# A change to a kernel

A Trainium2 kernel in Tile for eight cores. Each change is traced through the code before it is run; then its result is given, and at the end why.

## The inputs

From the reference program:

~~~python
D_MODEL = 1024
BATCH = 1
SEQ = 256
DEPTH = 2
N_MIXERS = 2
S5_GROUP = 16
S5_GROUPS = D_MODEL // S5_GROUP
S5_STATE = 64
HEAD_DIM = 64
N_HEADS = D_MODEL // HEAD_DIM
D_ATTN = N_HEADS * HEAD_DIM
DILATED_PAIRS = ((128, 1), (512, 4), (2048, 16))
N_DIL_GROUPS = len(DILATED_PAIRS)
ATTN_BLOCK = 128
N_BUCKETS = 32
MAX_DISTANCE = 2048
D_FF = ((8 * D_MODEL // 3 + 127) // 128) * 128
N_EXPERTS = 8
TOP_K = 2
D_FF_EXPERT = 7 * D_MODEL // 2
N_S5_LAYERS = (DEPTH + 1) // 2
N_ATTN_LAYERS = DEPTH // 2
DEEPNORM_ALPHA = (2 * DEPTH) ** 0.25
DEEPNORM_BETA = (8 * DEPTH) ** -0.25
LN_EPS = 1e-5
NEG_INF = -1e30
kernel_name = 'hybrid_s5_dilated_attn_moe_deepnorm'
~~~

The reference program's inputs, by name, type and shape, before any split over the cores:

~~~text
x: bfloat16 [1, 256, 1024]
s5_w_in: bfloat16 [1, 1024, 1024]
s5_a_re: bfloat16 [1, 64, 64]
s5_a_im: bfloat16 [1, 64, 64]
s5_log_dt: bfloat16 [1, 64]
s5_b_re: bfloat16 [1, 64, 64, 16]
s5_b_im: bfloat16 [1, 64, 64, 16]
s5_c_re: bfloat16 [1, 64, 16, 64]
s5_c_im: bfloat16 [1, 64, 16, 64]
s5_d: bfloat16 [1, 1024]
s5_w_glu: bfloat16 [1, 1024, 2048]
attn_w_qkv: bfloat16 [1, 1024, 9216]
attn_w_o: bfloat16 [1, 1024, 1024]
rel_bias: bfloat16 [32, 16]
ffn_w1: bfloat16 [1, 1024, 2816]
ffn_w3: bfloat16 [1, 1024, 2816]
ffn_w2: bfloat16 [1, 2816, 1024]
moe_w_router: bfloat16 [1, 1024, 8]
moe_w1: bfloat16 [1, 8, 1024, 3584]
moe_w3: bfloat16 [1, 8, 1024, 3584]
moe_w2: bfloat16 [1, 8, 3584, 1024]
ln_g: bfloat16 [2, 2, 1024]
ln_b: bfloat16 [2, 2, 1024]
~~~

## The kernel

This version passes the check below. Parts that the changes do not touch are left out, as marked.

~~~python
import math
import numpy as np
import ml_dtypes
import concourse.bass as bass
from concourse import mybir
bf = mybir.dt.bfloat16
f32 = mybir.dt.float32
i32 = mybir.dt.int32
DepSync = mybir.DependencyClass.Sync
DepReason = mybir.DependencyReason.DATA
DependencyInfo = mybir.DependencyInfo
ACT = mybir.ActivationFunctionType
ALU = mybir.AluOpType
AX = mybir.AxisListType
ALPHA = 4 ** 0.25
EPS = 1e-5
NEG = -1e30
DIL = (1, 4, 16)
def input_shard_spec():
    A = ("core_a", "core_b", "hbm")
    B = ("core_a", "core_b")
    return {
# ... lines 23 to 41 left out
def _bucket(d):
    d = np.maximum(d, 0)
    large = 16 + (np.log(np.maximum(d, 1) / 16) / math.log(2048 / 16) * 16).astype(np.int64)
    large = np.minimum(large, 31)
    return np.where(d < 16, d, large).astype(np.int32)
def _consts():
    p = np.arange(128)
    ident = np.eye(128)
# ... lines 50 to 65 left out
def _onehot():
    m = np.arange(384)
    d = 255 - m
    oh = np.zeros((33, 3, 384))
    for g, dil in enumerate(DIL):
        ok = (d >= 0) & (d % dil == 0)
        if dil == 1:
            ok &= d <= 128
        b = _bucket(np.maximum(d, 0))
        oh[b[ok], g, m[ok]] = 1
        oh[32, g, ~ok] = NEG
    return oh.reshape(33, 1152).astype(ml_dtypes.bfloat16)
def kernel(tc, ins, outs):
    nc = tc.nc
    ET = mybir.EngineType
    G = [list(range(8))]
    V, SC, GP, PE = nc.vector, nc.scalar, nc.gpsimd, nc.tensor
    R1, R3, R2, RP, END = 0, 57344, 114688, 172032, 211456
    with tc.sbuf_pool(name="arena", bufs=1) as A, tc.psum_pool(name="ps", bufs=1) as PS, \
            tc.manual_schedule(engines={ET.SP, ET.PE, ET.Activation, ET.DVE}):
        off = {}
        class Region:
            def __init__(self, lo, hi):
                self.at, self.hi = lo, hi
            def __call__(self, shape, dt, name, n=1):
                off[name] = self.at
                size = (int(np.prod(shape[1:])) * (2 if dt == bf else 4) + 31) // 32 * 32
                out = []
                for i in range(n):
                    assert self.at + size <= self.hi, (name, self.at, size, self.hi)
                    out.append(A.tile(shape, dt, name="%s%d" % (name, i), offset=self.at))
                    self.at += size
                return out if n > 1 else out[0]
        def bank(name):
            return PS.tile([128, 512], f32, name=name, tag="a", bufs=3)
        def bbank(name):
            return PS.tile([128, 1024], bf, name=name, tag="a", bufs=3)
        def wide(name):
            return PS.tile([128, 1024], f32, name=name, tag="w", bufs=2)
        def exchange(dst, src, pat, kind):
            with tc.collective(replica_groups=G, shared_outs=[dst], sems=1) as cc:
                (r,) = cc.sems
                n = cc.remote_dma_broadcast_einops(dst, src, remote_sem=r, **{kind: pat})
                cc.wait_inc(r, n, acquire=[dst])
        def ag(dst, src):
            exchange(dst, src, "R p f -> S p R f", "repeat")
        def ag_rows(dst, src):
            exchange(dst, src, "R a b d -> S (R a) b d", "repeat")
        def a2a(dst, src):
            exchange(dst, src, "R p S c -> S p R c", "rearrange")
        chain = []
        def load(out, in_, depth=4):
            i = nc.sync.dma_start(out=out, in_=in_)
            if len(chain) >= depth:
                tc.add_manual_dep(i.ins, chain[-depth].ins.name, DependencyInfo(DepSync, DepReason))
            chain.append(i)
        def stt(out, a, s, b, op0=ALU.mult, op1=ALU.add):
            V.scalar_tensor_tensor(out, a, s, b, op0, op1)
        S1, S3, S2, SP_ = Region(R1, R3), Region(R3, R2), Region(R2, RP), Region(RP, END)
        pid_s = nc.sync.partition_id()
        pid_v = nc.vector.partition_id()
        a4 = S1([128, 2, 4], bf, "a4")
        l4 = S1([128, 4], bf, "l4")
        nc.sync.dma_start(out=a4[:, 1], in_=ins["s5_a_im"][0].rearrange("(j g) p -> (g p) j", j=4))
        ldv = ins["s5_log_dt"][0].rearrange("(j g) -> g j", j=4)
        for g in range(2):
            SC.dma_start(out=l4[g * 64:(g + 1) * 64], in_=ldv[g:g + 1, :].to_broadcast([64, 4]))
        SC.dma_start(out=a4[:, 0], in_=ins["s5_a_re"][0].rearrange("(j g) p -> (g p) j", j=4))
        xin = S1([128, 1024], bf, "xin", 2)
        for a in range(2):
            nc.sync.dma_start(out=xin[a][:], in_=ins["x"][0, a * 128:(a + 1) * 128])
        ctab = nc.inline_tensor(_consts(), name="ctab")
        ohtab = nc.inline_tensor(_onehot(), name="ohtab")
        cst = SP_([128, 872], bf, "cst")
        GP.dma_start(out=cst[:, 0:488], in_=ctab[:, 0:488])
        ident, iota = cst[:, 0:128], cst[:, 128:384]
        mskb = cst[:, 384:416].rearrange("p (j g) -> p j g", j=4)
        mskc = cst[:, 416:424]
        low8 = cst[:, 424:488].rearrange("p (e f) -> p e f", e=8)
        cst2 = cst[:, 488:872]
        anti, tri, eyes = cst[:, 488:616], cst[:, 616:744], cst[:, 744:872]
        bri = S1([128, 2, 4, 16], bf, "bri")
        cri = S1([128, 2, 64], bf, "cri")
        dsk = S1([128, 1], bf, "dsk")
        win = S3([128, 8, 128], bf, "win")
        for c, nm in enumerate(("re", "im")):
            nc.sync.dma_start(out=bri[:, c], in_=ins["s5_b_" + nm][0].rearrange("(j g) p c -> (g p) j c", j=4))
# ... lines 153 to 155 left out
        nc.sync.dma_start(out=dsk[:], in_=ins["s5_d"][0].rearrange("(p o) -> p o", o=1))
        lnrow = S1([64, 128], bf, "lnrow")
        rb = S1([33, 2], bf, "rb")
        oh = S1([33, 1152], bf, "oh")
        wr = SP_([128, 8, 8], bf, "wr")
        hpi = SP_([128, 1], f32, "hpi")
        epsv = SP_([128, 1], f32, "epsv")
        onesb = SP_([128, 128], bf, "onesb")
        onesm = SP_([128, 128], bf, "onesm")
        for t, val in ((hpi, math.pi / 2), (epsv, 0.0), (onesb, 1.0), (onesm, 1.0 / 1024), (rb, 1.0)):
            GP.memset(t[:], val)
        GP.dma_start(out=lnrow[0:32, :], in_=ins["ln_g"][:].rearrange("i j (k p) -> (i j k) p", p=128))
        GP.dma_start(out=lnrow[32:64, :], in_=ins["ln_b"][:].rearrange("i j (k p) -> (i j k) p", p=128))
        GP.dma_start(out=oh[:], in_=ohtab[:])
        GP.dma_start(out=rb[0:32, :], in_=ins["rel_bias"][:])
        GP.dma_start(out=cst2, in_=ctab[:, 488:872])
        GP.dma_start(out=wr[:], in_=ins["moe_w_router"][0].rearrange("(k p) e -> p k e", p=128))
        def warm(n):
            scratch = PS.tile([128, 512], f32, name="scratch", tag="d", bufs=1)
            for _ in range(n):
                PE.matmul(scratch[:, 0:384], ident, cst[:, 0:384], start=True, stop=True)
        MAGIC = 12582912.0
        T = lambda n: S1([128, 4], f32, n)
# ... lines 179 to 182 left out
        TB = S3([128, 4, 3, 256], bf, "TB")
# ... lines 184 to 187 left out
        BT = S3([128, 8, 128], bf, "BT")
        CT = S3([128, 4, 128], bf, "CT")
        CN = S3([128, 4, 128], bf, "CN")
# ... lines 191 to 196 left out
        def table_ops(j):
            return [lambda: V.tensor_scalar(rt[j][:], iota, fr[:, j:j + 1], None, ALU.mult),
                    lambda: V.tensor_scalar(rk[j][:], rt[j][:], MAGIC, -MAGIC, ALU.add, ALU.add),
                    lambda: V.tensor_sub(rt[j][:], rt[j][:], rk[j][:])]
        def table_act(j):
            SC.activation(rk[j][:], rt[j][:], ACT.Abs)
            SC.activation(TB[:, j, 2], rt[j][:], ACT.Sin, scale=2 * math.pi)
            SC.activation(TB[:, j, 1], rk[j][:], ACT.Sin, scale=-2 * math.pi, bias=hpi[:])
            SC.activation(TB[:, j, 0], rt[j][:], ACT.Sin, scale=-2 * math.pi)
        def window(j):
            t = TB[:, j, 0]
            return bass.AP(tensor=t.tensor, offset=t.offset, ap=[list(t.ap[0]), [256, 2], [256, 2], [1, 256]])
        def xhalf(a):
            px = bbank("px")
            for k in range(8):
                PE.transpose(px[:, k * 128:(k + 1) * 128], xin[a][:, k * 128:(k + 1) * 128], ident)
            SC.copy(xT[:, :, a * 128:(a + 1) * 128], px[:].rearrange("p (k t) -> p k t", k=8))
# ... lines 214 to 236 left out
        qo = [lambda: V.tensor_mul(s2[:], sh1[:], sh1[:]),
# ... lines 238 to 251 left out
              lambda: V.tensor_mul(b1[3][:], bri[:, 0], qib),
              lambda: V.tensor_sub(bb[:, 0], b1[0][:], b1[1][:]),
              lambda: V.tensor_add(bb[:, 1], b1[2][:], b1[3][:])]
        to[3]()
        for i in range(9):
# ... lines 257 to 260 left out
        for c in range(2):
            for eng, j0 in ((V, 0), (GP, 2)):
                eng.tensor_mul(bblk[:, c, j0:j0 + 2], bb[:, c, j0:j0 + 2].unsqueeze(2).to_broadcast([128, 2, 8, 16]),
                               mskb[:, j0:j0 + 2].unsqueeze(3).to_broadcast([128, 2, 8, 16]))
        for o in to[9:]:
            o()
        V.tensor_copy(dskf[:], dsk[:])
        V.tensor_scalar(dd[:], ident, dskf[:], None, ALU.mult)
        for c in range(2):
            GP.tensor_mul(cblk[:, c], cri[:, c].unsqueeze(1).to_broadcast([128, 8, 64]),
                          mskc.unsqueeze(2).to_broadcast([128, 8, 64]))
        pu = wide("pu")
        for k in range(8):
            PE.matmul(pu[:, 0:256], win[:, k], xT[:, k], start=(k == 0), stop=(k == 7))
        SC.copy(uT[:], pu[:, 0:256])
        table_act(1)
        pb1 = bbank("pb1")
        for i in range(8):
            PE.transpose(pb1[:, i * 128:(i + 1) * 128], bblk[:, i % 2, i // 2].rearrange("p g c -> p (g c)"), ident)
        for c in range(2):
            V.tensor_copy(BT[:, c * 4:c * 4 + 4].rearrange("p a b -> p (a b)"), pb1[:, c * 512:(c + 1) * 512])
        py = wide("py")
        bu = S3([128, 2, 256], bf, "bu", 4)
        M = S3([128, 2, 2, 256], bf, "M", 2)
        g_ = S3([128, 2, 256], bf, "g_", 4)
        P_ = S3([128, 2, 2, 256], bf, "P_", 4)
        def bu_mm(j):
            pj = bank("pj")
            PE.matmul(pj[:, 0:256], BT[:, 2 * j], uT[:], start=True, stop=True)
            PE.matmul(pj[:, 256:512], BT[:, 2 * j + 1], uT[:], start=True, stop=True)
            SC.copy(bu[j][:].rearrange("p a b -> p (a b)"), pj[:])
        pvs = {}
        def pre(j):
            V.tensor_mul(M[j % 2][:], window(j), bu[j][:].unsqueeze(1).to_broadcast([128, 2, 2, 256]))
            pvs[j] = bank("pv")
            for x_ in range(2):
                PE.matmul(pvs[j][:], ident, M[j % 2][:, :, x_], start=(x_ == 0), stop=(x_ == 1))
        def scan(j):
            mb_ = mag[:, j:j + 1].to_broadcast([128, 256])
            for o in range(2):
                V.tensor_tensor_scan(g_[j][:, o], mb_, pvs[j][:, o * 256:(o + 1) * 256], 0.0, ALU.mult, ALU.add)
        def post(j):
            (V if j >= 2 else GP).tensor_mul(P_[j][:], window(j), g_[j][:].unsqueeze(1).to_broadcast([128, 2, 2, 256]))
        def cmm(j):
            for o, w_ in ((0, CT), (1, CN)):
                for x_ in range(2):
                    PE.matmul(py[:, 0:256], w_[:, j], P_[j][:, o, x_], start=False, stop=(j == 3 and o == 1 and x_ == 1))
        bu_mm(0)
        bu_mm(1)
        pre(0)
        table_act(2)
        bu_mm(2)
        pre(1)
        scan(0)
        post(0)
        bu_mm(3)
        table_act(3)
        scan(1)
        post(1)
        pre(2)
        pre(3)
        pc1 = bbank("pc1")
        for i in range(8):
            PE.transpose(pc1[:, i * 128:(i + 1) * 128], cblk[:, i // 4, (i % 4) * 2:(i % 4) * 2 + 2].rearrange("p g c -> p (g c)"), ident)
        SC.copy(CT[:].rearrange("p b c -> p (b c)"), pc1[:, 0:512])
        SC.activation(CN[:].rearrange("p b c -> p (b c)"), pc1[:, 512:1024], ACT.Copy, scale=-1.0)
        SC.preload_act_table_set("gelu_apprx_tanh_and_others")
        PE.matmul(py[:, 0:256], dd[:], uT[:], start=True, stop=False)
        scan(2)
        post(2)
        cmm(0)
        cmm(1)
        scan(3)
        post(3)
        pt = bbank("pt_ln")
        PE.transpose(pt[:, 0:64], lnrow[:], ident[0:64, 0:64])
        lnf = SP_([128, 2, 4, 8], f32, "lnf")
        bv = S1([2, 1152], bf, "bv")
        pb = wide("pbias")
        pbs = (pb[0:2, 0:384], pb[0:2, 512:896], bank("pbc")[0:2, 0:384])
        for g in range(3):
            PE.matmul(pbs[g], rb[:], oh[:, g * 384:(g + 1) * 384], start=True, stop=True)
        SC.copy(lnf[:].rearrange("p a b c -> p (a b c)"), pt[:, 0:64])
        for g in range(3):
            SC.copy(bv[:, g * 384:(g + 1) * 384], pbs[g])
        cmm(2)
        cmm(3)
        gT = S3([128, 256], bf, "gT")
        SC.activation(gT[:], py[:, 0:256], ACT.Gelu_apprx_tanh)
        XT = SP_([128, 8, 256], bf, "XT", 2)
        gA = XT[0]
        ag(gA[:], gT[:])
        SC.preload_act_table_set("silu_and_others")
        res0 = SP_([128, 8, 32], bf, "res0")
        V.tensor_copy(res0[:], xT[:, :, bass.ds(pid_v * 32, 32)])
        bscr = nc.dram_tensor("bscr", [2, 3, 384], bf)
        bm = SP_([128, 6, 256], bf, "bm")
        wglu = S3([128, 8, 256], bf, "wglu")
        load(wglu[:], ins["s5_w_glu"][0].rearrange("(k p) c -> p k c", p=128))
        wqkv = S2([128, 8, 9, 128], bf, "wqkv")
        wo = S2([128, 1024], bf, "wo")
        qz = S2([128, 3, 2, 256], bf, "qz")
        kT = S2([128, 3, 256], bf, "kT")
        vz = S2([128, 2, 3, 2, 128], bf, "vz")
        pp = S2([128, 768], bf, "pp", 2)
        pT = S2([128, 6, 128], bf, "pT", 2)
        dg = S2([128, 128], bf, "dg", 2)
        oT = S2([128, 256], bf, "oT")
        assert S2.at <= R2 + 37376
        F2 = Region(R2 + 37376, RP)
        fw1 = F2([128, 8, 352], bf, "fw1")
        fw3 = F2([128, 8, 352], bf, "fw3")
        fw2 = F2([128, 3, 1024], bf, "fw2")
        hid = F2([128, 3, 256], bf, "hid")
        fsl = F2([128, 256], bf, "fsl")
        x2c = Region(R2 + 37376, RP)([128, 8, 256], bf, "x2c")
        for k in (0, 4):
            load(fw1[:, k:k + 4], ins["ffn_w1"][0, k * 128:(k + 4) * 128].rearrange("(k p) f -> p k f", p=128))
        for k in (0, 4):
            load(fw3[:, k:k + 4], ins["ffn_w3"][0, k * 128:(k + 4) * 128].rearrange("(k p) f -> p k f", p=128))
        load(fw2[:, 0:2], ins["ffn_w2"][0, 0:256].rearrange("(k p) f -> p k f", p=128))
        load(fw2[0:96, 2], ins["ffn_w2"][0, 256:352])
        wq = ins["attn_w_qkv"][0].rearrange("(k p) (i c) -> p k i c", p=128, i=9)
        for i in range(9):
            load(wqkv[:, :, i, :], wq[:, :, i, bass.ds(pid_s * 128, 128)])
            if i == 5:
                nc.sync.dma_start(out=bscr[:].rearrange("h g m -> h (g m)"), in_=bv[:])
        load(wo[:], ins["attn_w_o"][0])
        bsrc = bscr[0, 0]
        nc.sync.dma_start(out=bm[:], in_=bass.AP(tensor=bsrc.tensor, offset=bsrc.offset, ap=[[1, 128], [384, 6], [1, 256]]))
        w2 = {}
        def load_w2s(which):
            for i in which:
                w2[i] = Region(R2 + i * 7168, RP)([128, 7, 512], bf, "w2_%d_" % i)
                load_w2(i, w2[i])
        def load_w(w_, nm):
            for e in range(2):
                for k in range(8):
                    for c in range(2):
                        load(w_[e][k][:, c * 896:(c + 1) * 896], ins[nm][0, e, k * 128:(k + 1) * 128, c * 896:(c + 1) * 896])
        def load_w2(i, w):
            h, e, q = i // 4, i // 2 % 2, i % 2
            v = ins["moe_w2"][0, e, :, h * 512:(h + 1) * 512].rearrange("(f p) d -> p f d", p=128)
            for f0, f1 in ((0, 2), (2, 4), (4, 6), (6, 7)):
                load(w[:, f0:f1], v[:, q * 7 + f0:q * 7 + f1])
        W1R = Region(R1, R3)
        w1 = [W1R([128, 1792], bf, "w1_%d_" % e, 8) for e in range(2)]
        load_w(w1, "moe_w1")
        warm(10)
        vgs = S3([128, 8, 64], bf, "vgs")
        for i in range(2):
            pg = bank("pg")
            for k in range(8):
                PE.matmul(pg[:, 0:256], wglu[:, k, i * 128:(i + 1) * 128], gA[:, k], start=(k == 0), stop=(k == 7))
            (V.tensor_copy if i else SC.copy)(vgs[:, :, i * 32:(i + 1) * 32], pg[:, 0:256].rearrange("p (s t) -> p s t", s=8))
        vgr = S3([128, 8, 64], bf, "vgr")
        a2a(vgr[:], vgs[:])
        warm(20)
        th = S3([128, 4, 64], f32, "th")
        SC.activation(th[:], vgr[:, 4:8], ACT.Tanh, scale=0.5)
        SC.preload_act_table_set("natural_log_exp_and_others")
        sv = S3([128, 4, 64], f32, "sv")
        hb = S3([128, 8, 32], f32, "hb")
        V.tensor_scalar(hb[:].rearrange("p a t -> p (a t)"), vgr[:, 0:4].rearrange("p a c -> p (a c)"), 0.5, None, ALU.mult)
        stt(sv[:].rearrange("p a t -> p (a t)"), res0[:].rearrange("p a t -> p (a t)"), ALPHA, hb[:].rearrange("p a t -> p (a t)"))
        z = SP_([128, 8, 32], f32, "z")
        zc = SP_([128, 8, 32], f32, "zc")
        zz = SP_([128, 8, 64], bf, "zz")
        ob = SP_([128, 8, 32], bf, "ob", 2)
        rs = SP_([128, 3, 32], f32, "rs")
        V.tensor_mul(hb[:].rearrange("p a t -> p (a t)"), hb[:].rearrange("p a t -> p (a t)"), th[:].rearrange("p a t -> p (a t)"))
        V.tensor_add(z[:].rearrange("p a t -> p (a t)"), hb[:].rearrange("p a t -> p (a t)"), sv[:].rearrange("p a t -> p (a t)"))
        W3R = Region(R3, R2)
        w3 = [W3R([128, 1792], bf, "w3_%d_" % e, 8) for e in range(2)]
        load_w(w3, "moe_w3")
        res = SP_([128, 8, 32], f32, "res")
        def layer_norm(idx, o, wn=0):
            SC.activation(zz[:, :, 32:64], z[:], ACT.Square)
            V.tensor_copy(zz[:, :, 0:32], z[:])
            pm = bank("pm")
            for k in range(8):
                PE.matmul(pm[:, 0:64], onesm[:], zz[:, k], start=(k == 0), stop=(k == 7))
            warm(wn)
            SC.activation(rs[:, 0], pm[:, 0:32], ACT.Square)
            V.tensor_sub(zc[:], z[:], pm[:, 0:32].unsqueeze(1).to_broadcast([128, 8, 32]))
            stt(rs[:, 1], pm[:, 32:64], EPS, rs[:, 0], ALU.add, ALU.subtract)
            SC.activation(rs[:, 2], rs[:, 1], ACT.Ln, bias=epsv[:])
            SC.activation(rs[:, 2], rs[:, 2], ACT.Exp, scale=-0.5)
            V.tensor_mul(zc[:], zc[:], lnf[:, 0, idx].unsqueeze(2).to_broadcast([128, 8, 32]))
            V.tensor_mul(zc[:], zc[:], rs[:, 2].unsqueeze(1).to_broadcast([128, 8, 32]))
            V.tensor_add(o[:], zc[:], lnf[:, 1, idx].unsqueeze(2).to_broadcast([128, 8, 32]))
            if idx < 3:
                GP.tensor_add(res[:], zc[:], lnf[:, 1, idx].unsqueeze(2).to_broadcast([128, 8, 32]))
        flat = lambda t: t[:].rearrange("p k t -> p (k t)")
        layer_norm(0, ob[0], 30)
        x1T = XT[1]
        ag(x1T[:], flat(ob[0]))
        SC.preload_act_table_set("silu_and_others")
        def kslice(t, k):
            return t[:, :, k * 32:(k + 1) * 32]
        RED = SP_.at
        part = SP_([128, 8, 8, 32], bf, "part")
        got = SP_([128, 8, 256], bf, "got")
        def reduce_to_owner(mk, res):
            for kp in range(4):
                pk = bank("pk")
                for i in range(2):
                    mk(kp * 2 + i, pk[:, i * 256:(i + 1) * 256])
                (V.tensor_copy if kp % 2 else SC.copy)(
                    part[:, :, kp * 2:kp * 2 + 2, :], pk[:].rearrange("p (k s t) -> p s k t", k=2, s=8))
            a2a(got[:], part[:].rearrange("p s k t -> p s (k t)"))
            warm(14)
            pr = bank("pr")
            for s in range(8):
                PE.matmul(pr[:, 0:256], ident, got[:, s], start=(s == 0), stop=(s == 7))
            stt(flat(z), flat(res), ALPHA, pr[:, 0:256])
        for f in range(3):
            n = 128 if f < 2 else 96
            ph = bank("ph")
            for c, w_ in enumerate((fw1, fw3)):
                for k in range(8):
                    PE.matmul(ph[0:n, c * 256:(c + 1) * 256], w_[:, k, f * 128:f * 128 + n], kslice(x1T, k), start=(k == 0), stop=(k == 7))
            SC.activation(fsl[0:n], ph[0:n, 0:256], ACT.Silu)
            V.tensor_mul(hid[0:n, f], fsl[0:n], ph[0:n, 256:512])
        SC.preload_act_table_set("natural_log_exp_and_others")
        def ffn2(k, o):
            for f in range(3):
                n = 128 if f < 2 else 96
                PE.matmul(o, fw2[0:n, f, k * 128:(k + 1) * 128], hid[0:n, f], start=(f == 0), stop=(f == 2))
        reduce_to_owner(ffn2, res)
        layer_norm(1, ob[1], 30)
        x2T = XT[0]
        ag(x2T[:], flat(ob[1]))
        eye = SP_([128, 2, 8], f32, "eye")
        V.tensor_copy(eye[:].rearrange("p a b -> p (a b)"), eyes[:, bass.ds(pid_v * 16, 16)])
        GP.memset(qz[:], 0.0)
        GP.memset(vz[:], 0.0)
        V.tensor_copy(x2c[:].rearrange("p k (r t) -> p r k t", r=8), x2T[:].rearrange("p r (k t) -> p r k t", k=8))
        for g in range(3):
            pq = bank("pq")
            for c in range(2):
                for k in range(8):
                    PE.matmul(pq[:, c * 256:(c + 1) * 256], wqkv[:, k, g * 3 + c], kslice(x2T, k), start=(k == 0), stop=(k == 7))
            SC.activation(qz[0:64, g, 0], pq[0:64, 0:256], ACT.Copy, scale=0.125)
            SC.activation(qz[64:128, g, 1], pq[64:128, 0:256], ACT.Copy, scale=0.125)
            V.tensor_copy(kT[:, g], pq[:, 256:512])
        pp = pp + Region(R2 + 41472, R2 + 43008)([128, 384], bf, "ppb", 2)
        mx = SP_([128, 4], f32, "mx")
        sm = SP_([128, 4], f32, "sm")
        units = [(1, 0), (1, 1), (0, 0), (0, 1)]
        psc = {}
        for u, (qt, h) in enumerate(units):
            nk = 128 * (qt + 1)
            psc[u] = wide("psc") if qt else bank("psc")
            for g in range(3):
                o = psc[u][:, g * nk:(g + 1) * nk]
                PE.matmul(o, qz[:, g, h, qt * 128:(qt + 1) * 128], kT[:, g, 0:nk], start=True, stop=False)
                PE.matmul(o, anti, bm[:, h * 3 + g, 256 - nk:256], start=False, stop=True)
            V.tensor_reduce(mx[:, u:u + 1], psc[u][:, 0:3 * nk], AX.X, ALU.max, negate=True)
            SC.activation(pp[u][:, 0:3 * nk], psc[u][:, 0:3 * nk], ACT.Exp, bias=mx[:, u:u + 1], accum_out=sm[:, u:u + 1])
        for a in range(2):
            pvv = PS.tile([128, 512], f32, name="pvv", tag="d", bufs=1) if a == 0 else bank("pvv")
            for k in range(8):
                PE.matmul(pvv[:, 0:384], x2c[:, k, a * 128:(a + 1) * 128], wqkv[:, k, 2::3, :], start=(k == 0), stop=(k == 7))
            pv4 = pvv[:, 0:384].rearrange("p (g h c) -> p g h c", g=3, h=2)
            V.tensor_copy(vz[:, a, :, 0, 0:64], pv4[:, :, 0])
            V.tensor_copy(vz[:, a, :, 1, 64:128], pv4[:, :, 1])
        load_w2s((6, 7, 5))
        po = PS.tile([128, 512], f32, name="po", tag="d", bufs=1)
        def attend(u):
            qt, h = units[u]
            nk = 128 * (qt + 1)
            nb = 3 * (qt + 1)
            V.reciprocal(sm[:, u:u + 1], sm[:, u:u + 1])
            V.tensor_scalar(dg[u % 2][:], ident, sm[:, u:u + 1], None, ALU.mult)
            for b0 in range(0, nb, 3):
                ptp = bank("ptp")
                for b in range(3):
                    PE.matmul(ptp[:, b * 128:(b + 1) * 128], pp[u][:, (b0 + b) * 128:(b0 + b + 1) * 128], dg[u % 2][:], start=True, stop=True)
                (V.tensor_copy if b0 else SC.copy)(pT[u % 2][:, b0:b0 + 3].rearrange("p a b -> p (a b)"), ptp[:, 0:384])
        def pv(u):
            qt, h = units[u]
            nb = 3 * (qt + 1)
            for b in range(nb):
                g, kt = b // (qt + 1), b % (qt + 1)
                PE.matmul(po[:, qt * 128:(qt + 1) * 128], vz[:, kt, g, h], pT[u % 2][:, b], start=(h == 0 and b == 0), stop=(h == 1 and b == nb - 1))
        attend(0)
        attend(1)
        pv(0)
        attend(2)
        pv(1)
        attend(3)
        pv(2)
        pv(3)
        V.tensor_copy(oT[:], po[:, 0:256])
        def wo_mm(k, o):
            PE.matmul(o, wo[:, k * 128:(k + 1) * 128], oT[:], start=True, stop=True)
        reduce_to_owner(wo_mm, res)
        load_w2s((0, 1, 2, 3, 4))
        x3o = ob[0]
        layer_norm(2, x3o)
        SC.preload_act_table_set("silu_and_others")
        pl = bank("pl")
        for b in range(2):
            for k in range(8):
                PE.matmul(pl[0:16, b * 8:b * 8 + 8], x3o[:, k, b::2], wr[:, k], start=(k == 0), stop=(k == 7))
        lg = SP_([16, 2, 8], f32, "lg")
        t8 = SP_([16, 2, 8], f32, "t8")
        cmp_ = SP_([16, 2, 8, 8], f32, "cmp_")
        eq_ = SP_([16, 2, 8, 8], f32, "eq_")
        rk8 = SP_([16, 2, 8], f32, "rk8")
        gl = SP_([16, 2, 8], f32, "gl")
        s12 = SP_([16, 2], f32, "s12")
        V.tensor_copy(lg[:].rearrange("p b e -> p (b e)"), pl[0:16, 0:16])
        for b in range(2):
            V.max(t8[:, b], lg[:, b])
        V.tensor_add(s12[:], t8[:, :, 0], t8[:, :, 1])
        stt(gl[:], lg[:], 2.0, s12[:].unsqueeze(2).to_broadcast([16, 2, 8]), ALU.mult, ALU.subtract)
        SC.activation(gl[:], gl[:], ACT.Tanh, scale=0.5)
        oth = lg[:].unsqueeze(2).to_broadcast([16, 2, 8, 8])
        own = lg[:].unsqueeze(3).to_broadcast([16, 2, 8, 8])
        V.tensor_tensor(eq_[:], oth, own, ALU.is_equal)
        V.tensor_tensor(cmp_[:], oth, own, ALU.is_gt)
        V.tensor_mul(eq_[:], eq_[:], low8[0:16].unsqueeze(1).to_broadcast([16, 2, 8, 8]))
        V.tensor_add(cmp_[:], cmp_[:], eq_[:])
        V.tensor_reduce(rk8[:], cmp_[:], AX.X, ALU.add)
        V.tensor_scalar(rk8[:], rk8[:], 1.5, 0.5, ALU.is_lt, ALU.mult)
        gs = SP_([16, 2, 8], f32, "gs")
        stt(gs[:], gl[:], 1.0, rk8[:], ALU.add, ALU.mult)
        MP = Region(RED, SP_.hi)
        xg = MP([128, 2, 8, 256], bf, "xg")
        assert MP.at <= SP_.at
        gAll = SP_([128, 2, 8], f32, "gAll")
        xt3 = Region(off["XT"], off["XT"] + 4096)([16, 2, 1024], bf, "xt3")
        for b in range(2):
            px = bbank("px3")
            for k in range(8):
                PE.transpose(px[0:16, k * 128:(k + 1) * 128], x3o[:, k, b::2], ident)
            (V.tensor_copy if b else SC.copy)(xt3[:, b], px[0:16])
        x3 = SP_([128, 2, 1024], bf, "x3")
        print("SP", SP_.at, END)
        with tc.collective(replica_groups=G, shared_outs=[gAll[:], x3[:]], sems=2) as cc:
            rows = "R a b d -> S (R a) b d"
            n0 = cc.remote_dma_broadcast_einops(gAll[:], gs[:], remote_sem=cc.sems[0], repeat=rows)
            n1 = cc.remote_dma_broadcast_einops(x3[:], xt3[:], remote_sem=cc.sems[1], repeat=rows)
            cc.wait_inc(cc.sems[0], n0, acquire=[gAll[:]])
            cc.wait_inc(cc.sems[1], n1, acquire=[x3[:]])
        warm(20)
        mp = [bank("mp%d" % i) for i in range(3)]
        for i in range(3):
            V.memset(mp[i][:], 0.0)
        XR = Region(off["XT"], off["XT"] + 8192)
        act0 = XR([128, 14, 256], bf, "act0")
        act1 = Region(R1, R3)([128, 14, 256], bf, "act1")
        gm = SP_([128, 2, 2, 8], f32, "gm")
        gt = SP_([128, 2, 2], f32, "gt")
        for b in range(2):
            V.tensor_mul(gm[:, b], gAll[:, b].unsqueeze(1).to_broadcast([128, 2, 8]), eye[:])
        V.tensor_reduce(gt[:], gm[:], AX.X, ALU.add)
        sel = SP_([128, 2, 2], f32, "sel")
        selb = SP_([128, 2, 2], bf, "selb")
        V.tensor_scalar(selb[:], gt[:], 0.0, None, ALU.is_gt)
        V.tensor_scalar(sel[:], gt[:], 0.0, None, ALU.is_gt)
        ppos = wide("ppos")
        PE.matmul(ppos[:, 4:6], onesb[:], selb[:, 0], start=True, stop=False)
        PE.matmul(ppos[:, 4:6], onesb[:], selb[:, 1], start=False, stop=True)
        PE.matmul(ppos[:, 0:2], tri, selb[:, 0], start=True, stop=True)
        PE.matmul(ppos[:, 2:4], tri, selb[:, 1], start=True, stop=False)
        PE.matmul(ppos[:, 2:4], onesb[:], selb[:, 0], start=False, stop=True)
        cnt = SP_([1, 8], i32, "cnt")
        V.tensor_scalar(cnt[:, 0:2], ppos[0:1, 4:6], 1.0, None, ALU.max)
        pos = SP_([128, 2, 2], f32, "pos")
        V.tensor_copy(pos[:].rearrange("p a b -> p (a b)"), ppos[:, 0:4])
        S = Region(off["bm"], off["bm"] + 3072)([128, 2, 2, 256], bf, "S")
        Sg = SP_([128, 2, 2, 256], bf, "Sg")
        for e in range(2):
            for b in range(2):
                V.tensor_scalar(S[:, b, e], iota, pos[:, b, e:e + 1], sel[:, b, e:e + 1], ALU.is_equal, ALU.mult)
        def shapes(eng):
            out = []
            for i in range(2):
                n = eng.value_load(cnt[0:1, i:i + 1], min_val=1, max_val=256)
                big = (n - 1) // 128
                rows = []
                for j, shape in enumerate(([(1, n)], [(1, n), (256, 4)], [(1, big * 127 + 1)], [(1, big * 255 + 1)])):
                    r = eng.shape_register(3 + 4 * i + j)
                    eng.move_shape([r], [shape])
                    rows.append(r)
                out.append(rows)
            return out
        pn, an, vn = shapes(PE), shapes(SC), shapes(V)
        def dyn(ap, r):
            return ap.shape_from_register(r)
        for e in range(2):
            for kh in range(2):
                p_ = wide("pgx")
                for k4 in range(4):
                    k = kh * 4 + k4
                    for b in range(2):
                        PE.matmul(dyn(p_[:, k4 * 256:(k4 + 1) * 256], pn[e][0]), x3[:, b, k * 128:(k + 1) * 128], dyn(S[:, b, e], pn[e][0]), start=(b == 0), stop=(b == 1))
                dst = xg[:, e, kh * 4:kh * 4 + 4]
                src = p_[:].rearrange("p (k n) -> p k n", k=4)
                if kh:
                    V.tensor_copy(dyn(dst, vn[e][1]), dyn(src, vn[e][1]))
                else:
                    SC.activation(dyn(dst, an[e][1]), dyn(src, an[e][1]), ACT.Copy)
        for e in range(2):
            for b in range(2):
                V.tensor_scalar(Sg[:, b, e], iota, pos[:, b, e:e + 1], gt[:, b, e:e + 1], ALU.is_equal, ALU.mult)
        sl = Region(off["z"], off["z"] + 2048)([128, 256], f32, "sl", 2)
        for i in range(2):
            GP.memset(sl[i][:], 0.0)
        acts = (act0, act1)
        it = 0
        sgT = SP_([128, 2, 2, 256], bf, "sgT")
        for e in range(2):
            for f in range(14):
# ... lines 678 to 684 left out
                if it == 4:
                    pst = PS.tile([128, 2, 2, 2, 128], bf, name="pst", tag="w", bufs=2)
# ... lines 687 to 694 left out
        Y = Region(R1 + 7168, R1 + 28672)
# ... lines 696 to 704 left out
        def y_mm(kb):
            h, c = kb // 4, kb % 4
            pys[kb] = bank("pyb")
            for e in range(2):
                for f in range(14):
                    PE.matmul(dyn(pys[kb][:, e * 256:(e + 1) * 256], pn[e][0]), w2[h * 4 + e * 2 + f // 7][:, f % 7, c * 128:(c + 1) * 128], dyn(acts[e][:, f], pn[e][0]), start=(f == 0), stop=(f == 13))
            y = yT[kb % 2]
            SC.activation(dyn(y[:, 0], an[0][0]), dyn(pys[kb][:, 0:256], an[0][0]), ACT.Copy)
            V.tensor_copy(dyn(y[:, 1], vn[1][0]), dyn(pys[kb][:, 256:512], vn[1][0]))
        def y_out(kb):
            h, c = kb // 4, kb % 4
            y, s_ = yT[kb % 2], ys[kb % 2]
            p_ = wide("pyt")
            pt_ = p_[:, 0:512].rearrange("p (e c d) -> p e c d", e=2, c=2)
            for e in range(2):
                PE.matmul(pt_[:, e, 0], y[:, e, 0:128], ident, start=True, stop=True)
                PE.matmul(dyn(pt_[:, e, 1], pn[e][2]), y[:, e, 128:256], dyn(ident, pn[e][2]), start=True, stop=True)
            V.tensor_copy(s_[:, :, 0], pt_[:, :, 0])
            SC.activation(dyn(s_[:, 0, 1], an[0][2]), dyn(pt_[:, 0, 1], an[0][2]), ACT.Copy)
            SC.activation(dyn(s_[:, 1, 1], an[1][2]), dyn(pt_[:, 1, 1], an[1][2]), ACT.Copy)
        def y_comb(kb):
            h, c = kb // 4, kb % 4
            s_ = ys[kb % 2]
            pc = bank("pc2")
            PE.matmul(pc[:, 0:256], s_[:, 0, 0], sgT[:, 0, 0], start=True, stop=False)
            for e in range(2):
                PE.matmul(dyn(pc[:, 0:256], pn[e][3]), s_[:, e, 1], dyn(sgT[:, e, 1], pn[e][3]), start=False, stop=False)
            PE.matmul(pc[:, 0:256], s_[:, 1, 0], sgT[:, 1, 0], start=False, stop=True)
            (SC.copy if kb % 2 else V.tensor_copy)(partm[h][:, :, c, :], pc[:, 0:256].rearrange("p (s t) -> p s t", s=8))
# ... lines 734 to 760 left out
~~~

## The check

Each version is built for the chip and then run in the instruction-level simulator with its race detector on. The run must end, and the outputs must be finite and agree with the reference within bounds. A version can fail by a data race, a semaphore race, a deadlock, NaN or inf, wrong values, a read of memory that it has not written, or a refusal by the build. The simulator fills memory that was never written with NaN and refuses most reads of bytes that still belong to an earlier tile. Tile gives a tile its slot at its first write; tiles of one tag take their slots in the order in which the code first writes them, while other ready work may be reordered; a deadlock over slots is found when the kernel is built.

## Change 1, to the kernel above

~~~diff
--- before.py
+++ after.py
@@ -119,6 +119,7 @@
             if len(chain) >= depth:
                 tc.add_manual_dep(i.ins, chain[-depth].ins.name, DependencyInfo(DepSync, DepReason))
             chain.append(i)
+        flat_ = lambda t: t[:].rearrange("p k t -> p (k t)")
         def stt(out, a, s, b, op0=ALU.mult, op1=ALU.add):
             V.scalar_tensor_tensor(out, a, s, b, op0, op1)
         S1, S3, S2, SP_ = Region(R1, R3), Region(R3, R2), Region(R2, RP), Region(RP, END)
@@ -300,7 +301,7 @@
             for o in range(2):
                 V.tensor_tensor_scan(g_[j][:, o], mb_, pvs[j][:, o * 256:(o + 1) * 256], 0.0, ALU.mult, ALU.add)
         def post(j):
-            (V if j >= 2 else GP).tensor_mul(P_[j][:], window(j), g_[j][:].unsqueeze(1).to_broadcast([128, 2, 2, 256]))
+            (V if j >= 3 else GP).tensor_mul(P_[j][:], window(j), g_[j][:].unsqueeze(1).to_broadcast([128, 2, 2, 256]))
         def cmm(j):
             for o, w_ in ((0, CT), (1, CN)):
                 for x_ in range(2):
@@ -308,7 +309,16 @@
         bu_mm(0)
         bu_mm(1)
         pre(0)
+        pt = bbank("pt_ln")
+        PE.transpose(pt[:, 0:64], lnrow[:], ident[0:64, 0:64])
+        lnf = SP_([128, 2, 4, 8], f32, "lnf")
+        bv = S1([2, 1152], bf, "bv")
+        pb = wide("pbias")
+        pbs = (pb[0:2, 0:384], pb[0:2, 512:896], PS.tile([128, 512], f32, name="pbc", tag="d", bufs=1)[0:2, 0:384])
+        for g in range(3):
+            PE.matmul(pbs[g], rb[:], oh[:, g * 384:(g + 1) * 384], start=True, stop=True)
         table_act(2)
+        SC.copy(lnf[:].rearrange("p a b c -> p (a b c)"), pt[:, 0:64])
         bu_mm(2)
         pre(1)
         scan(0)
@@ -324,25 +334,17 @@
             PE.transpose(pc1[:, i * 128:(i + 1) * 128], cblk[:, i // 4, (i % 4) * 2:(i % 4) * 2 + 2].rearrange("p g c -> p (g c)"), ident)
         SC.copy(CT[:].rearrange("p b c -> p (b c)"), pc1[:, 0:512])
         SC.activation(CN[:].rearrange("p b c -> p (b c)"), pc1[:, 512:1024], ACT.Copy, scale=-1.0)
+        for g in range(3):
+            SC.copy(bv[:, g * 384:(g + 1) * 384], pbs[g])
         SC.preload_act_table_set("gelu_apprx_tanh_and_others")
         PE.matmul(py[:, 0:256], dd[:], uT[:], start=True, stop=False)
         scan(2)
         post(2)
         cmm(0)
         cmm(1)
+        warm(6)
         scan(3)
         post(3)
-        pt = bbank("pt_ln")
-        PE.transpose(pt[:, 0:64], lnrow[:], ident[0:64, 0:64])
-        lnf = SP_([128, 2, 4, 8], f32, "lnf")
-        bv = S1([2, 1152], bf, "bv")
-        pb = wide("pbias")
-        pbs = (pb[0:2, 0:384], pb[0:2, 512:896], bank("pbc")[0:2, 0:384])
-        for g in range(3):
-            PE.matmul(pbs[g], rb[:], oh[:, g * 384:(g + 1) * 384], start=True, stop=True)
-        SC.copy(lnf[:].rearrange("p a b c -> p (a b c)"), pt[:, 0:64])
-        for g in range(3):
-            SC.copy(bv[:, g * 384:(g + 1) * 384], pbs[g])
         cmm(2)
         cmm(3)
         gT = S3([128, 256], bf, "gT")
@@ -364,7 +366,7 @@
         vz = S2([128, 2, 3, 2, 128], bf, "vz")
         pp = S2([128, 768], bf, "pp", 2)
         pT = S2([128, 6, 128], bf, "pT", 2)
-        dg = S2([128, 128], bf, "dg", 2)
+        dg = S2([128, 128], bf, "dg", 4)
         oT = S2([128, 256], bf, "oT")
         assert S2.at <= R2 + 37376
         F2 = Region(R2 + 37376, RP)
@@ -406,7 +408,7 @@
         W1R = Region(R1, R3)
         w1 = [W1R([128, 1792], bf, "w1_%d_" % e, 8) for e in range(2)]
         load_w(w1, "moe_w1")
-        warm(10)
+        warm(26)
         vgs = S3([128, 8, 64], bf, "vgs")
         for i in range(2):
             pg = bank("pg")
@@ -414,22 +416,22 @@
                 PE.matmul(pg[:, 0:256], wglu[:, k, i * 128:(i + 1) * 128], gA[:, k], start=(k == 0), stop=(k == 7))
             (V.tensor_copy if i else SC.copy)(vgs[:, :, i * 32:(i + 1) * 32], pg[:, 0:256].rearrange("p (s t) -> p s t", s=8))
         vgr = S3([128, 8, 64], bf, "vgr")
+        sv = S3([128, 8, 32], f32, "sv")
+        V.tensor_scalar(sv[:], res0[:], ALPHA, None, ALU.mult)
         a2a(vgr[:], vgs[:])
         warm(20)
         th = S3([128, 4, 64], f32, "th")
         SC.activation(th[:], vgr[:, 4:8], ACT.Tanh, scale=0.5)
         SC.preload_act_table_set("natural_log_exp_and_others")
-        sv = S3([128, 4, 64], f32, "sv")
         hb = S3([128, 8, 32], f32, "hb")
-        V.tensor_scalar(hb[:].rearrange("p a t -> p (a t)"), vgr[:, 0:4].rearrange("p a c -> p (a c)"), 0.5, None, ALU.mult)
-        stt(sv[:].rearrange("p a t -> p (a t)"), res0[:].rearrange("p a t -> p (a t)"), ALPHA, hb[:].rearrange("p a t -> p (a t)"))
         z = SP_([128, 8, 32], f32, "z")
         zc = SP_([128, 8, 32], f32, "zc")
         zz = SP_([128, 8, 64], bf, "zz")
         ob = SP_([128, 8, 32], bf, "ob", 2)
         rs = SP_([128, 3, 32], f32, "rs")
-        V.tensor_mul(hb[:].rearrange("p a t -> p (a t)"), hb[:].rearrange("p a t -> p (a t)"), th[:].rearrange("p a t -> p (a t)"))
-        V.tensor_add(z[:].rearrange("p a t -> p (a t)"), hb[:].rearrange("p a t -> p (a t)"), sv[:].rearrange("p a t -> p (a t)"))
+        V.tensor_scalar(flat_(hb), vgr[:, 0:4].rearrange("p a c -> p (a c)"), 0.5, None, ALU.mult)
+        stt(flat_(hb), flat_(th), 1.0, flat_(hb), ALU.add, ALU.mult)
+        V.tensor_add(flat_(z), flat_(hb), flat_(sv))
         W3R = Region(R3, R2)
         w3 = [W3R([128, 1792], bf, "w3_%d_" % e, 8) for e in range(2)]
         load_w(w3, "moe_w3")
@@ -461,11 +463,23 @@
         RED = SP_.at
         part = SP_([128, 8, 8, 32], bf, "part")
         got = SP_([128, 8, 256], bf, "got")
-        def reduce_to_owner(mk, res):
+        def reduce_to_owner(mk, res, two=None):
+            pks = []
+            if two:
+                pks = [(kp, bank("pk")) for kp in range(3)]
+                for pk in pks:
+                    two([pk], (0, 1))
             for kp in range(4):
-                pk = bank("pk")
-                for i in range(2):
-                    mk(kp * 2 + i, pk[:, i * 256:(i + 1) * 256])
+                if two and kp < 3:
+                    pk = pks[kp][1]
+                    two([pks[kp]], (2,))
+                elif two:
+                    pk = bank("pk")
+                    two([(kp, pk)], (0, 1, 2))
+                else:
+                    pk = bank("pk")
+                    for i in range(2):
+                        mk(kp * 2 + i, pk[:, i * 256:(i + 1) * 256])
                 (V.tensor_copy if kp % 2 else SC.copy)(
                     part[:, :, kp * 2:kp * 2 + 2, :], pk[:].rearrange("p (k s t) -> p s k t", k=2, s=8))
             a2a(got[:], part[:].rearrange("p s k t -> p s (k t)"))
@@ -483,16 +497,17 @@
             SC.activation(fsl[0:n], ph[0:n, 0:256], ACT.Silu)
             V.tensor_mul(hid[0:n, f], fsl[0:n], ph[0:n, 256:512])
         SC.preload_act_table_set("natural_log_exp_and_others")
-        def ffn2(k, o):
-            for f in range(3):
-                n = 128 if f < 2 else 96
-                PE.matmul(o, fw2[0:n, f, k * 128:(k + 1) * 128], hid[0:n, f], start=(f == 0), stop=(f == 2))
-        reduce_to_owner(ffn2, res)
+        def ffn2(pks, fs):
+            for kp, pk in pks:
+                for i in range(2):
+                    k = kp * 2 + i
+                    for f in fs:
+                        n = 128 if f < 2 else 96
+                        PE.matmul(pk[:, i * 256:(i + 1) * 256], fw2[0:n, f, k * 128:(k + 1) * 128], hid[0:n, f], start=(f == 0), stop=(f == 2))
+        reduce_to_owner(None, res, ffn2)
         layer_norm(1, ob[1], 30)
         x2T = XT[0]
         ag(x2T[:], flat(ob[1]))
-        eye = SP_([128, 2, 8], f32, "eye")
-        V.tensor_copy(eye[:].rearrange("p a b -> p (a b)"), eyes[:, bass.ds(pid_v * 16, 16)])
         GP.memset(qz[:], 0.0)
         GP.memset(vz[:], 0.0)
         V.tensor_copy(x2c[:].rearrange("p k (r t) -> p r k t", r=8), x2T[:].rearrange("p r (k t) -> p r k t", k=8))
@@ -505,6 +520,7 @@
             SC.activation(qz[64:128, g, 1], pq[64:128, 0:256], ACT.Copy, scale=0.125)
             V.tensor_copy(kT[:, g], pq[:, 256:512])
         pp = pp + Region(R2 + 41472, R2 + 43008)([128, 384], bf, "ppb", 2)
+        pT = pT + Region(R2 + 43008, RP)([128, 3, 128], bf, "pTb", 2)
         mx = SP_([128, 4], f32, "mx")
         sm = SP_([128, 4], f32, "sm")
         units = [(1, 0), (1, 1), (0, 0), (0, 1)]
@@ -523,35 +539,30 @@
             for k in range(8):
                 PE.matmul(pvv[:, 0:384], x2c[:, k, a * 128:(a + 1) * 128], wqkv[:, k, 2::3, :], start=(k == 0), stop=(k == 7))
             pv4 = pvv[:, 0:384].rearrange("p (g h c) -> p g h c", g=3, h=2)
+            for u in (2 * a, 2 * a + 1):
+                V.reciprocal(sm[:, u:u + 1], sm[:, u:u + 1])
+                V.tensor_scalar(dg[u][:], ident, sm[:, u:u + 1], None, ALU.mult)
             V.tensor_copy(vz[:, a, :, 0, 0:64], pv4[:, :, 0])
-            V.tensor_copy(vz[:, a, :, 1, 64:128], pv4[:, :, 1])
+            (V.tensor_copy if a == 0 else SC.copy)(vz[:, a, :, 1, 64:128], pv4[:, :, 1])
         load_w2s((6, 7, 5))
         po = PS.tile([128, 512], f32, name="po", tag="d", bufs=1)
         def attend(u):
             qt, h = units[u]
-            nk = 128 * (qt + 1)
-            nb = 3 * (qt + 1)
-            V.reciprocal(sm[:, u:u + 1], sm[:, u:u + 1])
-            V.tensor_scalar(dg[u % 2][:], ident, sm[:, u:u + 1], None, ALU.mult)
-            for b0 in range(0, nb, 3):
-                ptp = bank("ptp")
+            ptp = wide("ptp") if qt else bank("ptp")
+            for b0 in range(qt + 1):
                 for b in range(3):
-                    PE.matmul(ptp[:, b * 128:(b + 1) * 128], pp[u][:, (b0 + b) * 128:(b0 + b + 1) * 128], dg[u % 2][:], start=True, stop=True)
-                (V.tensor_copy if b0 else SC.copy)(pT[u % 2][:, b0:b0 + 3].rearrange("p a b -> p (a b)"), ptp[:, 0:384])
+                    PE.matmul(ptp[:, b0 * 512 + b * 128:b0 * 512 + (b + 1) * 128], pp[u][:, (b0 * 3 + b) * 128:(b0 * 3 + b + 1) * 128], dg[u][:], start=True, stop=True)
+                (V.tensor_copy if b0 else SC.copy)(pT[u][:, b0 * 3:b0 * 3 + 3].rearrange("p a b -> p (a b)"), ptp[:, b0 * 512:b0 * 512 + 384])
         def pv(u):
             qt, h = units[u]
             nb = 3 * (qt + 1)
             for b in range(nb):
                 g, kt = b // (qt + 1), b % (qt + 1)
-                PE.matmul(po[:, qt * 128:(qt + 1) * 128], vz[:, kt, g, h], pT[u % 2][:, b], start=(h == 0 and b == 0), stop=(h == 1 and b == nb - 1))
-        attend(0)
-        attend(1)
-        pv(0)
-        attend(2)
-        pv(1)
-        attend(3)
-        pv(2)
-        pv(3)
+                PE.matmul(po[:, qt * 128:(qt + 1) * 128], vz[:, kt, g, h], pT[u][:, b], start=(h == 0 and b == 0), stop=(h == 1 and b == nb - 1))
+        for u in range(4):
+            attend(u)
+        for u in range(4):
+            pv(u)
         V.tensor_copy(oT[:], po[:, 0:256])
         def wo_mm(k, o):
             PE.matmul(o, wo[:, k * 128:(k + 1) * 128], oT[:], start=True, stop=True)
@@ -571,9 +582,9 @@
         rk8 = SP_([16, 2, 8], f32, "rk8")
         gl = SP_([16, 2, 8], f32, "gl")
         s12 = SP_([16, 2], f32, "s12")
-        V.tensor_copy(lg[:].rearrange("p b e -> p (b e)"), pl[0:16, 0:16])
+        SC.copy(lg[:].rearrange("p b e -> p (b e)"), pl[0:16, 0:16])
         for b in range(2):
-            V.max(t8[:, b], lg[:, b])
+            V.max(t8[:, b], pl[0:16, b * 8:b * 8 + 8])
         V.tensor_add(s12[:], t8[:, :, 0], t8[:, :, 1])
         stt(gl[:], lg[:], 2.0, s12[:].unsqueeze(2).to_broadcast([16, 2, 8]), ALU.mult, ALU.subtract)
         SC.activation(gl[:], gl[:], ACT.Tanh, scale=0.5)
@@ -601,8 +612,8 @@
         print("SP", SP_.at, END)
         with tc.collective(replica_groups=G, shared_outs=[gAll[:], x3[:]], sems=2) as cc:
             rows = "R a b d -> S (R a) b d"
+            n1 = cc.remote_dma_broadcast_einops(x3[:], xt3[:], remote_sem=cc.sems[1], repeat=rows)
             n0 = cc.remote_dma_broadcast_einops(gAll[:], gs[:], remote_sem=cc.sems[0], repeat=rows)
-            n1 = cc.remote_dma_broadcast_einops(x3[:], xt3[:], remote_sem=cc.sems[1], repeat=rows)
             cc.wait_inc(cc.sems[0], n0, acquire=[gAll[:]])
             cc.wait_inc(cc.sems[1], n1, acquire=[x3[:]])
         warm(20)
@@ -612,15 +623,13 @@
         XR = Region(off["XT"], off["XT"] + 8192)
         act0 = XR([128, 14, 256], bf, "act0")
         act1 = Region(R1, R3)([128, 14, 256], bf, "act1")
-        gm = SP_([128, 2, 2, 8], f32, "gm")
         gt = SP_([128, 2, 2], f32, "gt")
-        for b in range(2):
-            V.tensor_mul(gm[:, b], gAll[:, b].unsqueeze(1).to_broadcast([128, 2, 8]), eye[:])
-        V.tensor_reduce(gt[:], gm[:], AX.X, ALU.add)
+        own2 = gAll[:, :, bass.ds((pid_v // 2) * 2, 2)]
         sel = SP_([128, 2, 2], f32, "sel")
         selb = SP_([128, 2, 2], bf, "selb")
-        V.tensor_scalar(selb[:], gt[:], 0.0, None, ALU.is_gt)
-        V.tensor_scalar(sel[:], gt[:], 0.0, None, ALU.is_gt)
+        V.tensor_scalar(selb[:], own2, 0.0, None, ALU.is_gt)
+        V.tensor_scalar(sel[:], own2, 0.0, None, ALU.is_gt)
+        V.tensor_copy(gt[:], own2)
         ppos = wide("ppos")
         PE.matmul(ppos[:, 4:6], onesb[:], selb[:, 0], start=True, stop=False)
         PE.matmul(ppos[:, 4:6], onesb[:], selb[:, 1], start=False, stop=True)
~~~

### Trace

1. The hunks in order.
 - `flat_` is a new view lambda.
 - `post(2)` moves from `V` to `GP`.
 - `pt_ln` (tag "a"), `lnf`, `bv` and `pbias` (tag "w") move up after `pre(0)`. `pbc` goes to tag "d".
 - The `bv` copies move up, and `warm(6)` is added.
 - `dg` gets 4 tiles in S2, and `warm(10)` becomes 26.
 - `sv` is computed before the a2a, and the GLU arithmetic is refactored.
 - `reduce_to_owner` takes `two`, with up to three `pk` banks open at once. `ffn2` is split over `fs`.
 - `eye` and `gm` are removed.
 - `pT` gains two tiles `pTb` at `R2 + 43008`.
 - The `dg` scaling moves into the `pvv` loop, and one `vz` copy goes to `SC`.
 - `attend` uses a wide `ptp`, and all four attends run before the pvs.
 - `lg` is copied by `SC`, and `V.max` reads PSUM.
 - The two broadcasts swap places.
 - `own2` is a runtime slice of `gAll`.

2. `post(2)` on GpSimd reads `TB` and `g_[2]` and writes `P_[2]`, all made by `S3(...)` in SBUF. The Trainium skill's GPSIMD page bars PSUM, and none is touched. `cmm(2)` reads `P_[2]` through a tracked tile, so Tile adds the wait.

3. Does the moved bias block close a cycle over tag "a" (three slots)?
 - First writes run pb1, pj0, pj1, pv0, pt_ln, pj2, pv1, pj3, pv2, pv3, pc1.
 - pv0 can take pb1's slot after the `BT` copies. pt_ln takes pj0's after `SC.copy(bu[0])`. pj2 takes pj1's after `SC.copy(bu[1])`.
 - pv1 can need pv0's slot, freed by `scan(0)`. On DVE, `scan(0)` is preceded only by the M[1] multiply, which needs `bu[1]` and not pv1.
 - pj3 can take pt_ln's slot after the `lnf` copy, which ACT does before the `bu[2]` copy.
 - pv2, pv3 and pc1 follow the bu copies and `scan(1)`. There is no cycle.

4. Tags "w" and "d" in the same block.
 - py's first write is the `dd` matmul, now after pbias. pbias and py fit the two slots once pu is released by `SC.copy(uT[:], ...)`.
 - `pbc` holds "d" until the third `bv` copy, which comes before `warm(6)` in code. ACT reaches that copy through the pc1 copies, which need only earlier PE work.
 - The scratch then takes the slot.

5. GLU arithmetic. The old z was alpha·res0 + h + h·th with h = 0.5·v. The new hb is (th+1)·h, and `sv` is alpha·res0. The sums are equal. `sv` is [128,8,32] f32, 1024 bytes as before, and is written before `z` reads it.

6. S2 in bytes: 18432 + 2048 + 3072 + 1536 + 3072 + 3072 + 3072 + 1024 + 512 = 35840, below the asserted 37376. `dg` with four tiles fits. Removing `eye` and `gm` only shrinks SP_.

7. Does splitting `ffn2` keep its sums?
 - Take kp = 0. `two([pk], (0, 1))` issues i=0 f=0 with start, i=0 f=1, i=1 f=0 with start, i=1 f=1. Both i halves are in one 2 KiB bank, columns 0:256 and 256:512.
 - The Trainium skill's PSUM page says a `first_mm` matmul clears the written bits of the whole bank on its quadrants. So the i=1 start clears the bits of columns 0:256.
 - Later `two([pks[kp]], (2,))` issues i=0 f=2 with start false. The bits there are clear, so it overwrites, and f=0 and f=1 of k=0 are lost.
 - For i=1 the bits are set and f=2 adds.
 - The same happens to k=2 and k=4. kp=3 runs (0,1,2) per half, so its sums are right.
 - The old code finished i=0 before starting i=1.
 - Three of eight output blocks therefore hold only the 96-row tail product, which is a wrong FFN output on every schedule that reaches the run.

8. `pTb` bytes. `Region(R2 + 43008, RP)` with [128,3,128] bf16 is 768 bytes each, so the two occupy R2+43008..44544. That lies in fw3's former bytes (R2+43008..48640), which are dead after the FFN. Does another tile use them? `load_w2s((6, 7, 5))` places w2_6 at `R2 + i * 7168` = R2+43008..50176. The two overlap.

9. Which claims the bytes first?
 - The code writes w2_6 at `load_w2s((6, 7, 5))`, before any `attend`. `pT[2]` is first written by `SC.copy` in `attend(2)` (qt=0, b0=0), later in the code. A slot is taken at the first write, so the earlier `pTb` tile call claims nothing.
 - The w2_6 load needs fw3 and fw2 released, that is, the FFN finished. On SP it stands behind the w1 and w3 loads, `wo`, `bm` and the rest, and none of those waits on attention.
 - Both its place in the code and its readiness put w2_6 before `attend(2)`, which still needs the ag of `x2T`, QKV and softmax.

10. With w2_6 in place, `pT[2]` needs w2_6 released.
 - Its last readers are in `y_mm`, which indexes `w2[h * 4 + e * 2 + f // 7]`: with h=1, e=1 and f<7 that is 6.
 - `y_mm` reads `acts`, made from `xg`, from `x3`, from `x3o`, which comes from `reduce_to_owner(wo_mm, res)`, from `oT`, from `pv(2)`, which reads `pT[2]`.
 - So pT[2]'s first write waits on a release that waits on pT[2]. That is a cycle over bytes.

11. Is `ppb` a comparable case? It sits at R2+41472..43008, ends where w2_6 begins, and of the w2 tiles meets only w2_5 (35840..43008). Its first write is the Exp before the `load_w2s` call, so w2_5 waits for `attend(3)`, which does not need w2_5. That order is acyclic. `pTb` has the opposite order.

12. The attention PSUM. ptp for u=0,1 is wide, with b0 at column b0·512, each in its own bank. Each 128-column product starts and stops at once, so start's clearing harms nothing. The psc wides are freed by the Exp reads. `dg[u]` is written before its attend, with `sm[u]` from `accum_out`.

13. The remaining places.
 - `V.max` has one PSUM input, and VectorE may read PSUM.
 - The swapped broadcasts keep separate semaphores and their own counts.
 - `own2` takes columns 2·(pid//2)..+2, in range for 8 experts. Whether `eyes` selected the same columns rests on `_consts`, which is partly left out.

14. Weighing. Two faults stand. The lost partial sums in `ffn2` are certain, but show only when the kernel is run. The cycle between `pTb` and w2_6 follows from first-write order and is met when the kernel is built, before any value exists. If the scheduler placed `pT[2]` ahead of w2_6, the build would go through and wrong values would follow. The forecast is a deadlock over the arena bytes, with wrong values second.

Verdict before the run: it deadlocks (chance of passing: 2 in 100).

### Result

The version deadlocked.

~~~text
concourse.bass_interp.DeadlockException: Deadlock detected!
Tile yT0_2099 (needed by I-2109, InstMemset from kernel.py::712) is waiting for a slot of tag 'offset=7168 bytes=1024 bufs=1 align_bytes=32' of pool 'arena' (bufs=1); live tiles on the bytes of that tag's free slots: w1_0_2_463.
Tile yT1_2100 (needed by I-2110, InstMemset from kernel.py::712) is waiting for a slot of tag 'offset=8192 bytes=1024 bufs=1 align_bytes=32' of pool 'arena' (bufs=1); live tiles on the bytes of that tag's free slots: w1_0_2_463.
Tile ys0_2101 (needed by I-2111, InstMemset from kernel.py::712) is waiting for a slot of tag 'offset=9216 bytes=1024 bufs=1 align_bytes=32' of pool 'arena' (bufs=1); live tiles on the bytes of that tag's free slots: w1_0_2_463.
Tile ys1_2102 (needed by I-2112, InstMemset from kernel.py::712) is waiting for a slot of tag 'offset=10240 bytes=1024 bufs=1 align_bytes=32' of pool 'arena' (bufs=1); live tiles on the bytes of that tag's free slots: w1_0_2_463, w1_0_3_464.
Tile sl0_1578 (needed by I-1580, InstMemset from kernel.py::681) is waiting for a slot of tag 'offset=186528 bytes=1024 bufs=1 align_bytes=32' of pool 'arena' (bufs=1); all of that tag's slots are held by z0_589.
Tile sl1_1579 (needed by I-1581, InstMemset from kernel.py::681) is waiting for a slot of tag 'offset=187552 bytes=1024 bufs=1 align_bytes=32' of pool 'arena' (bufs=1); all of that tag's slots are held by zc0_590.
Tile pTb0_944 (needed by I-1052, InstTensorCopy from kernel.py::555) is waiting for a slot of tag 'offset=157696 bytes=768 bufs=1 align_bytes=32' of pool 'arena' (bufs=1); live tiles on the bytes of that tag's free slots: w2_6_0_1014.
Tile w2_2_0_1132 (needed by I-1133, InstDMACopy from kernel.py::118) is waiting for a slot of tag 'offset=129024 bytes=7168 bufs=1 align_bytes=32' of pool 'arena' (bufs=1); live tiles on the bytes of that tag's free slots: wo0_424.
[cut]
~~~

## Trying a fix

Steps 8 to 10 found this. `pTb0_944` at offset=157696, which is R2+43008, waits in I-1052 on live `w2_6_0_1014`, whose last readers in `y_mm` depend on `pT[2]`. The waits of `yT`, `sl` and `w2_2` printed before the cut follow. `XT[1]` is free during attention; step 7's `ffn2` start is mended too.

~~~diff
--- before.py
+++ after.py
@@ -504,5 +504,5 @@
                     for f in fs:
                         n = 128 if f < 2 else 96
-                        PE.matmul(pk[:, i * 256:(i + 1) * 256], fw2[0:n, f, k * 128:(k + 1) * 128], hid[0:n, f], start=(f == 0), stop=(f == 2))
+                        PE.matmul(pk[:, i * 256:(i + 1) * 256], fw2[0:n, f, k * 128:(k + 1) * 128], hid[0:n, f], start=(i == 0 and f == 0), stop=(f == 2))
         reduce_to_owner(None, res, ffn2)
         layer_norm(1, ob[1], 30)
@@ -521,5 +521,5 @@
             V.tensor_copy(kT[:, g], pq[:, 256:512])
         pp = pp + Region(R2 + 41472, R2 + 43008)([128, 384], bf, "ppb", 2)
-        pT = pT + Region(R2 + 43008, RP)([128, 3, 128], bf, "pTb", 2)
+        pT = pT + Region(off["XT"] + 4096, off["XT"] + 5632)([128, 3, 128], bf, "pTb", 2)
         mx = SP_([128, 4], f32, "mx")
         sm = SP_([128, 4], f32, "sm")
~~~

`x1T` is last read in the FFN, and `act0`, the next tile on its bytes, is written long after `pv(3)`; 2 × 768 bytes fill 4096..5632 exactly, clear of `x2T` and `xt3`. One start per `pk` bank leaves the second half's bits clear, so its f=0 overwrites and later products add. Risks: the simulator may object to a half without its own start, and `own2` may pick other columns than `eyes`, which rests on left-out lines. Chance of passing: 77 in 100.

The patched version stopped with an error in the simulator.

~~~text
concourse.bass_interp.WorkerFailure: Worker process crashed during simulation: 1 (exit code 1), 2 (exit code 1), 3 (exit code 1), 4 (exit code 1), 5 (exit code 1), 6 (exit code 1), 7 (exit code 1), 8 (exit code 1)
Worker 1 raised RuntimeError: I-779: start=False matmul into pk_763 outside an open accumulation group in that PSUM bank (none started, already stopped, or the data belongs to another group): missing start=True?
(The other workers' errors are in this exception's `raised`, and on stderr.)
~~~

### A second try, on top of the first

The first try's tile placement held: the build no longer reports a deadlock, and a fault that it hid shows. Its `start` mend for step 7 fell short. I-779 is a `start=False` matmul into `pk_763` without its own open group. With `start=(i == 0 and f == 0)` the half i=1 never starts a group, while `stop=(f == 2)` still ends one in each half. Hardware bits would give the right sums there, but the check wants an open group; which of those matmuls I-779 is, the message does not tell. Restoring `start=(f == 0)` alone brings back the lost sums. A repair must keep one group open per bank: the early pass issues f=0 and f=1 of i=0 only, and the later pass finishes i=0 with f=2 before i=1 runs all three. Six early groups, each with its own start, would need six banks, and tag "a" has three.

~~~diff
--- before.py
+++ after.py
@@ -500,9 +500,9 @@
         def ffn2(pks, fs):
             for kp, pk in pks:
-                for i in range(2):
+                for i in range(2 if 2 in fs else 1):
                     k = kp * 2 + i
-                    for f in fs:
+                    for f in (range(3) if i else fs):
                         n = 128 if f < 2 else 96
-                        PE.matmul(pk[:, i * 256:(i + 1) * 256], fw2[0:n, f, k * 128:(k + 1) * 128], hid[0:n, f], start=(i == 0 and f == 0), stop=(f == 2))
+                        PE.matmul(pk[:, i * 256:(i + 1) * 256], fw2[0:n, f, k * 128:(k + 1) * 128], hid[0:n, f], start=(f == 0), stop=(f == 2))
         reduce_to_owner(None, res, ffn2)
         layer_norm(1, ob[1], 30)
~~~

Each half now gets start at f=0, one addition at f=1 and stop at f=2, and i=1 starts only after i=0 has stopped, as in the passing kernel. Three early groups lie in three different banks, and kp=3 is unchanged in order. The count stays at 24 matmuls. What remains is whatever the simulator had not yet reached: the attention with four `dg`, `pTb` in `XT[1]`, and `own2` against the left-out `_consts`. Chance of passing: 83 in 100.

The patched version passed the check.

The run confirms, in the simulator and not on a chip, that `pTb` in `XT[1]` and one open group per bank pass together. The patch cures both faults and gives up early products for k=1, 3 and 5. The second try's "the early pass issues f=0 and f=1 of i=0 only" is no necessity: on a chip, by the rule of the written bits, one group over the bank, started once and stopped only at its last matmul, would keep them. No hunk was tested alone.

## Why change 1 failed

The rule that decides the case is Tile's: of tiles placed by offset that overlap, the first writes keep program order, and each waits for the last use of the earlier tile. Before the change, the two `pT` tiles lay below R2 + 37376, clear of w2_5, w2_6 and w2_7, and w2_4 was loaded only after the `pv` calls.

The second fault, in `ffn2`, falls under the PSUM rule of step 7, and before the change each half finished before the next began. The run of the first try adds the simulator's own rule, as its message puts it: these `start=False` matmuls need an open group in their bank, whether the bits would make a chip add or overwrite there.

On a chip. The build stops while the instructions are being ordered, so no program exists and nothing reaches a chip.

The trace in hindsight. The forecast was right. Steps 8 to 10 decided it: overlapping bytes, w2_6 written first, and its last reader downstream of `pT[2]`. Step 7's second fault, in `ffn2`, was never run, because the deadlock came first. Step 14 expected wrong values from it if the build went through. The first try's message also lists data that "belongs to another group", so the simulator would more likely have refused one of the matmuls of `ffn2`; no run shows which. It is not in the patched version, where i=0 stops before i=1 starts in each bank. The pass settles for the simulator the moved bias block (steps 3 and 4), the swapped broadcasts and `own2` (step 13), whose agreement with `eyes` rested on the partly left-out `_consts`.

To carry over. When a change places a new tile by hand at fixed offsets, list every other tile whose bytes overlap it, and check that the one written first in the code can be released without needing the other.
